# A change to a kernel

A Trainium2 kernel in Tile. Each change is traced through the code before it is run; then its result is given, and at the end why.

## The inputs

From the reference program:

~~~python
D_MODEL = 1024
BATCH = 1
SEQ = 512
DEPTH = 1
CHUNK = 64
N_MEM = 256
EPS = 1e-6
NEG_INF = -1e30
N_NORMS = 6
BRANCH_DIM = D_MODEL // 2
N_BRANCH = 3
HEAD_DIM = 64
A_Q_HEADS = BRANCH_DIM // HEAD_DIM
A_KV_HEADS = 2
A_GROUP = A_Q_HEADS // A_KV_HEADS
A_Q_DIM = A_Q_HEADS * HEAD_DIM
A_KV_DIM = A_KV_HEADS * HEAD_DIM
WINDOW = 128
WINDOW_CHUNKS = WINDOW // CHUNK
ATT_BLOCK = 128
SGU_CHUNK = 128
SGU_GROUPS = 4
SGU_DIM = BRANCH_DIM
SGU_GROUP_DIM = SGU_DIM // SGU_GROUPS
POOL_WINDOWS = (2, 4, 8, 16)
POOL_GROUPS = 4
POOL_DIM = BRANCH_DIM
POOL_GROUP_DIM = POOL_DIM // POOL_GROUPS
IN_SIZES = (A_Q_DIM, A_KV_DIM, A_KV_DIM, SGU_DIM, SGU_DIM, POOL_DIM, N_BRANCH * D_MODEL)
IN_DIM = A_Q_DIM + 2 * A_KV_DIM + 2 * SGU_DIM + POOL_DIM + N_BRANCH * D_MODEL
MEM_HEADS = 4
MEM_HEAD_DIM = 128
MEM_DIM = MEM_HEADS * MEM_HEAD_DIM
D_FF = 4 * D_MODEL
kernel_name = "hybrid_gated_parallel_streaming_trunk"
_drawn_inputs = setup_inputs
def setup_inputs(seed: int = 0) -> dict:
    key = jax.random.key(seed)
    ks = jax.random.split(key, 20)
    f32 = jnp.float32
    def dense(k, shape, fan_in):
        return jax.random.normal(k, shape, f32) * (fan_in ** -0.5)
    return {
        "x": jax.random.normal(ks[0], (BATCH, SEQ, D_MODEL), f32),
        "mem": jax.random.normal(ks[1], (BATCH, N_MEM, D_MODEL), f32),
        "g_norm": 1.0 + 0.1 * jax.random.normal(ks[2], (DEPTH, N_NORMS, D_MODEL), f32),
        "g_mem": 1.0 + 0.1 * jax.random.normal(ks[3], (DEPTH, D_MODEL), f32),
        "w_in": dense(ks[4], (DEPTH, D_MODEL, IN_DIM), D_MODEL),
        "attn_sinks": 0.5 * jax.random.normal(ks[5], (DEPTH, A_Q_HEADS), f32),
        "w_spatial": dense(ks[6], (DEPTH, SGU_GROUPS, SGU_CHUNK, SGU_CHUNK), SGU_CHUNK),
        "b_spatial": 1.0 + 0.1 * jax.random.normal(ks[7], (DEPTH, SGU_GROUPS, SGU_CHUNK), f32),
        "g_sgu": 1.0 + 0.1 * jax.random.normal(ks[8], (DEPTH, SGU_DIM), f32),
        "w_pool": dense(ks[9], (DEPTH, POOL_GROUPS, POOL_GROUP_DIM, POOL_GROUP_DIM), POOL_GROUP_DIM),
        "pool_scale": 1.0 + 0.1 * jax.random.normal(ks[10], (DEPTH, POOL_DIM), f32),
        "w_branch": dense(ks[11], (DEPTH, N_BRANCH, BRANCH_DIM, D_MODEL), BRANCH_DIM),
        "w_out": dense(ks[12], (DEPTH, D_MODEL, D_MODEL), D_MODEL),
        "w_q_mem": dense(ks[13], (DEPTH, D_MODEL, MEM_DIM), D_MODEL),
        "w_kv_mem": dense(ks[14], (DEPTH, D_MODEL, 2 * MEM_DIM), D_MODEL),
        "w_o_mem": dense(ks[15], (DEPTH, MEM_DIM, D_MODEL), MEM_DIM),
        "w_up": dense(ks[16], (DEPTH, D_MODEL, D_FF), D_MODEL),
        "w_down": dense(ks[17], (DEPTH, D_FF, D_MODEL), D_FF),
    }
def setup_inputs(seed=0):
    import zlib
    import numpy as np
    out = dict(_drawn_inputs(seed))
    spreads = {}
    factors = {'attn_sinks': 23.983}
    for name, (base, spread) in spreads.items():
        noise = np.random.default_rng([zlib.crc32(name.encode()), seed]).standard_normal(out[name].shape)
        drawn = base * np.exp(spread * noise) if base else spread * noise
        out[name] = __import__('jax').numpy.asarray(drawn.astype(out[name].dtype))
    for name, factor in factors.items():
        out[name] = (out[name] * factor).astype(out[name].dtype)
    return out
~~~

## The kernel

This version passes the check below. Parts that the changes do not touch are left out, as marked.

~~~python
import math
from contextlib import ExitStack
import numpy as np
import concourse.bass as bass
import concourse.tile as tile
from concourse import mybir
from concourse._compat import with_exitstack
F32 = mybir.dt.float32
F32R = mybir.dt.float32r
AF = mybir.ActivationFunctionType
ALU = mybir.AluOpType
AX = mybir.AxisListType
P = 128
D = 1024
S = 512
NT = S // P
KD = D // P
HALF = 256
M = 256
EPS = 1e-6
NEG = -8e30
NSLOT, NHALF, NBIG = 29, 9, 8
NRING = 6
WARM = 10
LAG = 2
FILL0 = 2
AHEAD = 4
UPK, UP0 = 4, 5
NPAIR = (2, 4, 4, 4)
FIRST = (0, 4, 12, 20, 28)
T_Q = 0
T_K = T_Q + 4
T_V = T_K + 1
T_SV = T_V + 1
T_SU = T_SV + 4
T_PC = T_SU + 4
T_GATE = T_PC + 4
T_BR = T_GATE + 24
T_OUT = T_BR + 12
T_QM = T_OUT + 8
T_KM = T_QM + 4
T_VM = T_KM + 4
T_OM = T_VM + 4
T_UP = T_OM + 4
T_DN = T_UP + 32
START = (T_K, T_V, T_Q)
N_W = T_DN + 32
C_ID, C_MA, C_M0, C_RC = 0, 128, 384, 640
C_N = 672
V_G, V_GM, V_PS = 0, 48, 56
V_N = 60
@with_exitstack
def trunk(ctx: ExitStack, tc: tile.TileContext, xT, xt0, memT, wst, cst, vec, rows, wsp, wpl, out):
    nc = tc.nc
    tn = ctx.enter_context(tc.tile_pool(name="tn", bufs=1))
    per = ctx.enter_context(tc.tile_pool(name="per", bufs=1))
    wp = ctx.enter_context(tc.tile_pool(name="wp", bufs=1))
    sl = ctx.enter_context(tc.tile_pool(name="sl", bufs=1))
    cp = ctx.enter_context(ExitStack())
    pp = cp.enter_context(tc.tile_pool(name="pp", bufs=8, space=bass.MemoryType.PSUM))
    cs = per.tile([P, C_N], F32, name="cs")
    vc = per.tile([P, 64], F32, name="vc")[:, :V_N]
    ident = cs[:, C_ID:C_ID + P]
    ones = tn.tile([P, 1], F32, name="ones")
    mhalf = tn.tile([P, 4], F32, name="mhalf")
    def slot(name, dt=F32, shape=None):
        return sl.tile(shape or [P, S], dt, name=name, tag="slot", bufs=NSLOT)
    late, extra = [], []
    def half(name):
        return late[1].tile([P, HALF], F32, name=name, tag="half", bufs=NHALF)
    def tiny(name, bufs=3):
        return tn.tile([P, 4], F32, name=name, tag=name, bufs=bufs)
    def pair(name, shape=None):
        return slot(name + "h", F32R, shape), slot(name + "l", F32R, shape)
    def pair_of(pool, name):
        return tuple(pool.tile([P, S], F32R, name=name + z, tag="act", bufs=2 * KD) for z in "hl")
    def bank(name="ps"):
        return pp.tile([P, 512], F32, name=name, tag="ps")
    keep = tc.keep_in_program_order
    def mm(*args, **kw):
        keep(nc.tensor.matmul(*args, **kw))
    def turn(o, i):
        keep(nc.tensor.transpose(o, i, ident))
    wdma = {}
    nparts = [0]
    def parts_of(name, shape=None):
        nparts[0] += 1
        more = nparts[0] % (NRING + len(extra))
        pool, n = (extra[more], 1) if more < len(extra) else (wp, NRING)
        return tuple(pool.tile(shape or [P, 1024], F32R, name=f"w{c}{name}", tag=f"w{c}", bufs=n) for c in ("hi", "lo"))
    nraw = [0]
    def wraw(i):
        nraw[0] += 1
        pool = late[0] if len(extra) > 1 and nraw[0] % 2 else wp
        return pool.tile([P, 1024], F32, name=f"wraw{i}", tag="wraw", bufs=2)
    def wtiles(i):
        return wraw(i), *parts_of(i)
    def wtile(i, fence=()):
        raw, hi, lo = wtiles(i)
        wdma[i] = nc.sync.dma_start(raw, wst[i]).ins
        with ExitStack() as c:
            for ins in fence:
                c.enter_context(tc.issue_after(ins))
            split(hi, lo, raw)
        return hi, lo
    def after(i, dst, src):
        with tc.issue_after(wdma[i]):
            nc.sync.dma_start(dst, src)
    def free(ins):
        return ins
    def split(hi, lo, src, order=free):
        return (order(nc.scalar.copy(hi, src)).ins,
                order(nc.vector.tensor_tensor(lo, src, hi.bitcast(F32), op=ALU.subtract)).ins)
    def split_scaled(hi, lo, src, g, order=free):
        order(nc.scalar.activation(hi, src, AF.Identity, scale=g))
        order(nc.vector.scalar_tensor_tensor(lo, src, g, hi.bitcast(F32), op0=ALU.mult, op1=ALU.subtract))
    def mm3(o, a, b, first, last):
        mm(o, lhsT=a[0], rhs=b[0], start=first, stop=False)
        mm(o, lhsT=a[0], rhs=b[1], start=False, stop=False)
        mm(o, lhsT=a[1], rhs=b[0], start=False, stop=last)
    def blk(w, j, n=P):
        return tuple(z[:, j * n:(j + 1) * n] for z in w)
    def cut(act, lo, hi):
        return tuple(z[:, lo:hi] for z in act)
    def halfcut(hf):
        return hf * HALF, (hf + 1) * HALF
    def gemm(w, act, j0, nk, ps, lo=0, hi=S):
        for k in range(nk):
            mm3(ps, blk(w, j0 + k), cut(act[k], lo, hi), k == 0, k == nk - 1)
    def sqacc(sacc, src, first, n, eng=None, order=free):
        if first:
            order(nc.scalar.activation(sacc, src, AF.Square))
        else:
            sq = half("sq") if n == HALF else slot("sq")
            order(nc.scalar.activation(sq, src, AF.Square))
            order((eng or nc.vector).tensor_tensor(sacc, sacc, sq, op=ALU.add))
    class Rstd:
        def __init__(self, sacc, n, dim=D):
            self.t = n // P
            ps = bank()
            for i in range(self.t):
                mm(ps[:, i:i + 1], lhsT=sacc[:, i * P:(i + 1) * P], rhs=ones, start=True, stop=True)
            ms, self.rs = tiny("ms"), tiny("rs", 4)
            nc.vector.tensor_scalar(ms[:, :self.t], ps[:, :self.t], 1.0 / dim, EPS, op0=ALU.mult, op1=ALU.add)
            nc.gpsimd.tensor_tensor(self.rs[:, :self.t], ms[:, :self.t], mhalf[:, :self.t], op=ALU.pow)
        def spread(self):
            ps = bank()
            for i in range(self.t):
                mm(ps[:, i * P:(i + 1) * P], lhsT=self.rs[:, i:i + 1].broadcast_to([P, P]), rhs=ident,
                   start=True, stop=True)
            return ps[:, :self.t * P]
        def copied(self):
            n = self.t * P
            t = half("rb") if n == HALF else slot("rb")
            self.end = nc.vector.tensor_copy(t, self.spread()).ins
            return t
    with ExitStack() as c1:
        a = c1.enter_context(tc.tile_pool(name="a", bufs=1))
        def whole(name, dt=F32, shape=None):
            return a.tile(shape or [P, 4, HALF], dt, name=name, tag="s", bufs=8)
        rows2 = [a.tile([P, 2, S], F32, name=f"xr{i}", tag="wq", bufs=4) for i in range(4)]
# ... lines 162 to 170 left out
        sink = tn.tile([P, 8], F32, name="sink")
# ... lines 172 to 196 left out
        def block(i, w=None, fence=()):
            ps = bank()
            gemm(w or wtile(i, fence), xg, 0, KD, ps)
            return ps
        def scaled(ps, name):
            t = slot(name)
            nc.vector.tensor_tensor(t, ps, rb0, op=ALU.mult)
            return t
# ... lines 205 to 213 left out
        def slot1(name, dt=F32, shape=None):
            return a.tile(shape or [P, S], dt, name=name, tag="slot1", bufs=4)
# ... lines 216 to 224 left out
        def quad(name, dt=F32R):
            return a.tile([P, 4, S], dt, name=name, tag="y", bufs=4)
        yah, yal = quad("yah"), quad("yal")
        nsink = tn.tile([P, 8], F32, name="nsink")
# ... lines 229 to 233 left out
        def products(n):
            ks = max(n - 1, 0) * P
            ps = {(h, bp): bank() for bp in range(2) for h in range(2)}
            for b in range(4):
                for x, y, z in ((0, 0, 0), (0, 1, 1), (1, 0, 2)):
                    for h in range(2):
                        r = slice(h * 64, (h + 1) * 64)
                        mm(ps[h, b // 2][:, b % 2 * 256:(b % 2 + 1) * 256], lhsT=q[b][x][r, n * P:(n + 1) * P],
                           rhs=kk[y][r, ks:ks + 256], start=z == 0, stop=z == 2)
            for h in range(2):
                raws[2 * n + h] = [ps[h, bp] for bp in range(2)]
        def scores(i):
# ... lines 246 to 255 left out
            sk = sink[:, 4 * h:4 * h + 4]
            nc.vector.scalar_tensor_tensor(ng, mx, -0.125, nsink[:, 4 * h:4 * h + 4], op0=ALU.mult, op1=ALU.min)
            maxed[i] = nc.vector.tensor_tensor(es, sk, ng, op=ALU.add).ins
            for b in range(4):
                z = prob[i][:, b, :]
                nc.scalar.activation(z, z, AF.Exp, bias=ng[:, b:b + 1], scale=0.125, accum_out=den[:, b:b + 1])
            exps.append(nc.scalar.activation(es, es, AF.Exp).ins)
            stats[i] = es, den, rd
        def normalised(i):
            es, den, rd = stats[i]
            nc.vector.tensor_tensor(den, den, es, op=ALU.add)
            nc.vector.reciprocal(rd, den)
            for b in range(4):
                z = prob[i][:, b, :]
                nc.scalar.activation(z, z, AF.Identity, scale=rd[:, b:b + 1])
        def turned(i):
            n, h = units[i]
            ptr[i] = tuple(whole(f"t{i}{z}", F32R, [P, 2, S]) for z in "hl")
            for kb in range(2 if n else 1):
                pt = bank()
                for b in range(4):
                    turn(pt[:, b * P:(b + 1) * P], prob[i][:, b, kb * P:(kb + 1) * P])
                ends[i] = split(*(z[:, kb, :] for z in ptr[i]), pt)
        def mixed(i):
            n, h = units[i]
            r = slice(h * 64, (h + 1) * 64)
            ks = max(n - 1, 0)
            po = bank()
            nb = 2 if n else 1
            for kb in range(nb):
                mm3(po, (vh[:, ks + kb, :], vl[:, ks + kb, :]), tuple(z[:, kb, :] for z in ptr[i]), kb == 0, kb == nb - 1)
            po4 = po[r].rearrange("p (b i) -> p b i", b=4)
            split(yah[r, :, n * P:(n + 1) * P], yal[r, :, n * P:(n + 1) * P], po4)
        def fence(j):
            i = j - FILL0 - AHEAD
            if i >= 0:
                return exps[min(i, len(exps) - 1)], maxed[min(i, len(exps) - 1)]
            return qend if j > 1 else (r0.end,)
        ssv = tn.tile([P, NT], F32, name="ssv")
        vn, wsv = [], []
        def vgate(t):
            if not wsv:
                wsv.extend(wtile(T_SV + i, fence(8 + i)) for i in range(4))
            ps = bank()
            for k in range(KD):
                mm3(ps, cut(xg[k], t * P, (t + 1) * P), blk(wsv[k // 2], k % 2, 512), k == 0, k == KD - 1)
            vn.append(ps)
        def vgelu(t):
            gv = slot1(f"gv{t}")
            nc.scalar.activation(gv, vn[t], AF.Gelu_apprx_tanh, scale=r0.rs[:, t:t + 1])
            nc.scalar.activation(slot("sq"), gv, AF.Square, accum_out=ssv[:, t:t + 1])
            vn[t] = gv
        c, u = quad("c", F32), quad("u", F32)
        def into(z, g, i, j):
            nc.vector.tensor_tensor(z[:, g, :], block(i, None, fence(j)), rb0, op=ALU.mult)
# ... lines 311 to 323 left out
        fill = [lambda g=g: into(c, g, T_PC + g, g) for g in range(4)] + [
            lambda g=g: into(u, g, T_SU + g, 4 + g) for g in range(4)] + [lambda t=t: vgate(t) for t in range(NT)]
        for i in range(len(units) + LAG):
            if i == 0:
                for _ in range(FILL0):
                    fill.pop(0)()
            if i < len(units):
                if i % 2 == 0:
                    products(i // 2)
                scores(i)
            if 1 <= i <= len(units):
                normalised(i - 1)
            if i >= LAG:
# ... lines 337 to 365 left out
        def sub(o, p, q):
            nc.vector.tensor_tensor(o, p, q, op=ALU.subtract)
        def add(o, p, q):
            nc.vector.tensor_tensor(o, p, q, op=ALU.add)
        def mul(o, p, q):
            nc.vector.tensor_tensor(o, p, q, op=ALU.mult)
        def each(y):
            return [tuple(z[:, b, :] for z in y) for b in range(4)]
        ys = {0: each((yah, yal))}
        ncr = tn.tile([P, NT], F32, name="nrs")
        nc.vector.tensor_scalar_mul(ncr, r0.rs, -1.0)
        xs = {i: tuple(whole(f"x{i}{z}", F32R) for z in "hl") for i in (5, 7, 6, 3)}
        def quarters(j):
            lo, hi = rows2[j], rows2[2 + j]
            with tc.issue_after(exps[-1]):
                for i in range(2):
                    for r, k in ((lo, 2 * j + i), (hi, 4 + 2 * j + i)):
                        nc.scalar.activation(r[:, i, :], r[:, i, :], AF.Identity, scale=vc[:, V_G + k:V_G + k + 1])
            a0, a1, b0, b1 = lo[:, :, :HALF], lo[:, :, HALF:], hi[:, :, :HALF], hi[:, :, HALF:]
            def cast(i, src, sign=None):
                h, l = (z[:, 2 * j:2 * j + 2, :] for z in xs[i])
                if sign:
                    split_scaled(h, l, src, sign)
                else:
                    split(h, l, src)
# ... lines 391 to 397 left out
            cast(3, b0)
        def block_of(i, j, tb):
            t = slice(tb * P, (tb + 1) * P)
            if i in xs:
                return tuple(z[:, j, t] for z in xs[i])
            hf, k = {1: (0, j), 2: (0, 4 + j), 4: (1, 4 + j)}[i]
            return tuple(z[:, hf * HALF + tb * P:hf * HALF + (tb + 1) * P] for z in xg[k])
        wq, sg, acc, pss = {}, {}, {}, {}
        def quarter(n, ab, of="wq"):
            got = []
            for pp in range(2):
                t = (a.tile([P, 1024], F32, name=f"wq{ab}", tag="wq", bufs=4) if of == "wq" else wraw(f"q{ab}"))
                nc.sync.dma_start(t, wst[T_GATE + 8 * n + 2 * ab + pp])
                got.append(t)
            return got
        def gathered(n):
            wq[0], wq[1] = quarter(n, 0), quarter(n, 1)
        def plus(q, n, ab):
            for pp in range(2):
                nc.gpsimd.dma_start(q[pp], wst[T_GATE + 8 * n + 2 * ab + pp], accum_op=ALU.add)
        def gready(n, i):
# ... lines 419 to 441 left out
            if i == 5:
                plus(wq[0], n, 3)
                plus(wq[1], n, 3)
            if i == 4 and n < 2:
                gathered(n + 1)
            return ws
        GROUP = {1: "y", 6: "y", 7: "y", 4: "y", 5: "z", 3: "z", 2: "x"}
        AT = {1: (0, 0), 2: (0, 0), 6: (0, 1), 3: (0, 1), 7: (1, 1), 4: (1, 0)}
        def gproduct(n, i, ws):
            for tb in range(2):
                g = GROUP[i]
                if i in (1, 5, 2):
                    pss[g, tb] = bank()
                ps = pss[g, tb]
                for j in range(4):
                    x1, w1 = block_of(i, j, tb), cut(ws[j // 2], j % 2 * 512, j % 2 * 512 + 512)
                    for z, (p1, q1) in enumerate(((0, 0), (0, 1), (1, 0))):
                        mm(ps, lhsT=x1[p1], rhs=w1[q1], start=i in (1, 5, 2) and j == 0 and z == 0,
                           stop=j == 3 and z == 2, skip_group_check=i not in (1, 5, 2))
                if i == 5:
                    continue
                hf, cc = AT[i]
                t = 2 * hf + tb
                if i in (1, 6, 7, 4):
                    sg[t, cc] = (slot1 if cc == hf else slot)(f"g{t}{cc}")
                z = sg[t, cc]
                if i in (1, 6, 7):
                    nc.scalar.copy(z, ps)
                if i == 2:
                    add(z, z, ps)
                if i == 7:
                    add(z, z, pss["z", tb])
                if i == 3:
                    add(z, z, ps)
                if i in (2, 3, 4, 7):
                    nc.scalar.activation(z, ps if i == 4 else z, AF.Sigmoid, scale=(ncr if cc else r0.rs)[:, t:t + 1])
                    if n == 0:
                        mul(acc[t, cc], acc[t, cc], z)
        def bunit(n, cc, t, ws):
            ps = bank()
            for b in range(4):
                mm3(ps, cut(ys[n][b], t * P, (t + 1) * P), cut(ws[b // 2], b % 2 * 512, b % 2 * 512 + 512), b == 0, b == 3)
            if n == 0:
                acc[t, cc] = slot(f"acc{t}{cc}")
                nc.scalar.copy(acc[t, cc], ps)
            else:
                z = sg[t, cc]
                mul(z, z, ps)
                add(acc[t, cc], acc[t, cc], z)
        def bready(n, cc):
            return [wtile(T_BR + 4 * n + 2 * cc + p) for p in range(2)]
        def spatial():
            yb = quad("ybh"), quad("ybl")
            ys[1] = each(yb)
            for g in range(4):
                ps = bank()
                for n in range(NT):
                    mm(ps[:, n * P:(n + 1) * P], lhsT=vn[n][:, g * P:(g + 1) * P], rhs=wsT[:, g, :], start=True, stop=True)
                t = slot(f"sp{g}")
                nc.vector.tensor_tensor(t.rearrange("p (n i) -> p n i", n=NT), ps.rearrange("p (n i) -> p n i", n=NT),
                                        bsp[:, g:g + 1, :].broadcast_to([P, NT, P]), op=ALU.add)
                mul(t, t, u[:, g, :])
                split(*ys[1][g], t)
        def pooled():
            ps = [bank() for _ in range(4)]
            for g in range(4):
                mm(ps[g], lhsT=wpool[:, g, :], rhs=c[:, g, :], start=True, stop=True)
            yc = quad("ych"), quad("ycl")
            ys[2] = each(yc)
            for g in range(4):
                split_scaled(*ys[2][g], ps[g], vc[:, V_PS + g:V_PS + g + 1])
        mg = []
        def merged(hf):
            if not mg:
                mg.extend(pair(f"mg{k}") for k in range(KD))
            for k in range(0, KD, 2):
                pt = bank()
                for kk2 in range(2):
                    for tb in range(2):
                        turn(pt[:, kk2 * HALF + tb * P:kk2 * HALF + (tb + 1) * P],
                             acc[2 * hf + tb, k // 4][:, (k % 4 + kk2) * P:(k % 4 + kk2 + 1) * P])
                for kk2 in range(2):
                    nc.scalar.copy(cut(mg[k + kk2], *halfcut(hf))[0], pt[:, kk2 * HALF:(kk2 + 1) * HALF])
                for kk2 in range(2):
                    hi, lo = cut(mg[k + kk2], *halfcut(hf))
                    end = nc.vector.tensor_tensor(lo, pt[:, kk2 * HALF:(kk2 + 1) * HALF], hi.bitcast(F32),
                                                  op=ALU.subtract).ins
            return end
        G = [1, 5, 2, 6, 7, 4, 3]
        steps = [("B", 0, 0), ("B", 0, 1), ("S",), ("P",)] + [("G", 0, i) for i in G] + [("G", 1, i) for i in G] + [
            ("B", 1, 0), ("B", 1, 1)] + [("G", 2, i) for i in G] + [("E", 0), ("E", 1)]
        got = {}
        def prepare(st):
            if st == ("B", 0, 1):
                quarters(0)
                for t in range(NT):
                    nc.vector.scalar_tensor_tensor(vn[t], vn[t], rsv[:, t:t + 1], gsg, op0=ALU.mult, op1=ALU.mult)
            if st == ("S",):
                quarters(1)
                gathered(0)
            if st[0] == "B":
                return bready(*st[1:])
            if st[0] == "G":
                return gready(*st[1:])
            if st[0] == "E":
                return bready(2, st[1])
        for n in range(-2, len(steps)):
            if n + 2 < len(steps):
                got[n + 2] = prepare(steps[n + 2])
            if n < 0:
                continue
            st = steps[n]
            if st[0] == "B":
                for t in range(NT):
                    bunit(*st[1:], t, got[n])
            if st[0] == "S":
                spatial()
            if st[0] == "P":
                pooled()
            if st[0] == "G":
                gproduct(*st[1:], got[n])
        e = got[len(steps) - 2], got[len(steps) - 1]
        for t in range(NT):
            for cc in range(2):
                bunit(2, cc, t, e[cc])
                if (t, cc) == (2, 0):
                    merged(0)
    late.append(ctx.enter_context(tc.tile_pool(name="late", bufs=1)))
    extra.append(late[0])
    x, xend = {}, {}
    def gvec(i, k):
        return vc[:, V_G + i * KD + k:V_G + i * KD + k + 1]
    def rstd(ss, name):
        ms, rs = tiny("ms")[:, 0:1], tiny(name, NT)[:, 0:1]
        nc.vector.scalar_tensor_tensor(ms, ss[:, 0:1], EPS, ss[:, 1:2], op0=ALU.add, op1=ALU.add)
        nc.gpsimd.tensor_tensor(rs, ms, mhalf[:, 0:1], op=ALU.pow)
        return rs
    def squares(ss, c, src):
        nc.scalar.activation(slot("sq"), src, AF.Square, scale=1.0 / 32, accum_out=ss[:, c:c + 1])
    def residual(t, ss, yg):
        rs = rstd(ss, "ry")
        for c in range(2):
            xend[t] = nc.vector.scalar_tensor_tensor(x[t][c], yg[c], rs, x[t][c], op0=ALU.mult, op1=ALU.add).ins
    def factor(t):
        ss = tiny("sx")
        for c in range(2):
            squares(ss, c, x[t][c])
        return rstd(ss, "rx")
    def by_channel(hf, dst, gi):
        for k in range(0, KD, 2):
            pt = bank()
            for j in range(2):
                for tb in range(2):
                    turn(pt[:, j * HALF + tb * P:j * HALF + (tb + 1) * P],
                         x[2 * hf + tb][k // 4][:, (k % 4 + j) * P:(k % 4 + j + 1) * P])
            for j in range(2):
                nc.scalar.activation(cut(dst[k + j], *halfcut(hf))[0], pt[:, j * HALF:(j + 1) * HALF], AF.Identity,
                                     scale=gvec(gi, k + j))
            for j in range(2):
                hi, lo = cut(dst[k + j], *halfcut(hf))
                nc.vector.scalar_tensor_tensor(lo, pt[:, j * HALF:(j + 1) * HALF], gvec(gi, k + j), hi.bitcast(F32),
                                               op0=ALU.mult, op1=ALU.subtract)
    with ExitStack() as c2:
        m = c2.enter_context(tc.tile_pool(name="m", bufs=1))
        late.append(m)
        def big(name, dt=F32, shape=None):
            return m.tile(shape or [P, 4, HALF], dt, name=name, tag="big", bufs=NBIG)
        ssm = half("ssm")
        mh = [(big(f"mh{i}", F32R), big(f"ml{i}", F32R)) for i in range(2)]
        mx = [tuple(z[:, k % 4, :] for z in mh[k // 4]) for k in range(KD)]
        mt = {}
        def fetched(k):
            mt[k] = half(f"mt{k}")
            nc.gpsimd.dma_start(mt[k], memT[k * P:(k + 1) * P, :])
        def memory(k):
            if k + 4 < KD:
                fetched(k + 4)
            split_scaled(*mx[k], mt[k], vc[:, V_GM + k:V_GM + k + 1])
            sqacc(ssm, mt[k], k == 0, M, nc.gpsimd)
        for k in range(4):
            fetched(k)
        def grow(name, at):
            g = big(name, F32, [P, 1024])
            nc.gpsimd.dma_start(g, rows[0:1, at:at + 1024].broadcast_to([P, 1024]))
            return g
        g1, ygs, sss = grow("g1", 2056), {}, {}
        wout = {}
        yg0 = [big(f"yg{i}", F32, [P, 2, S]) for i in range(2)]
        def projected(c, t):
            ps = bank()
            for k in range(KD):
                mm3(ps, cut(mg[k], t * P, (t + 1) * P), blk(wout[c, k // 2], k % 2, 512), k == 0, k == KD - 1)
            if c == 0:
                sss[t] = tiny("sy", NT)
            squares(sss[t], c, ps)
            ygs[t, c] = slot("yg") if c else yg0[t // 2][:, t % 2, :]
            mul(ygs[t, c], ps, g1[:, c * 512:(c + 1) * 512])
            if c:
                residual(t, sss[t], (ygs[t, 0], ygs[t, 1]))
# ... lines 641 to 664 left out
        def keys(h):
            ps = bank()
            gemm(wtile(T_KM + h), mx, 0, KD, ps[:, :M], 0, M)
            t = half("kt")
            nc.vector.tensor_tensor(t, ps[:, :M], rbm, op=ALU.mult)
            kend.append(split(*(z[:, h % 2, :] for z in km[h // 2]), t))
# ... lines 671 to 677 left out
        rsc = [tn.tile([P, NT], F32, name=f"rsc{i}") for i in range(2)]
# ... lines 679 to 682 left out
        def act(name, shape=None, dt=F32R):
            return m.tile(shape or [P, S], dt, name=name, tag="act", bufs=2 * KD)
        def queries(*hs):
            w, ps = [wtile(T_QM + h) for h in hs], [bank() for h in hs]
            for k in range(KD):
                for z, p in zip(w, ps):
                    mm3(p, blk(z, k), xm[k], k == 0, k == KD - 1)
            for h, p in zip(hs, ps):
                qm[h] = pair(f"qm{h}")
                qend[h] = split(*qm[h], p)
        def mscores(h):
# ... lines 694 to 697 left out
            for i in range(2):
# ... lines 699 to 703 left out
                for j in range(2):
                    nc.scalar.activation(s[:, j, :], ps[:, j, :], AF.Exp, bias=ng[:, j:j + 1],
                                         scale=rsc[0][:, 2 * i + j:2 * i + j + 1], accum_out=den[:, j:j + 1])
                nc.vector.reciprocal(rd, den)
                mul(s, s, rd.unsqueeze(2).broadcast_to([P, 2, M]))
        def values(t):
            if not wvm:
                wvm.extend(wtile(T_VM + i, ()) for i in range(4))
            ps = bank()
            for k in range(KD):
                mm3(ps, cut(mx[k], t * P, (t + 1) * P), blk(wvm[k // 2], k % 2, 512), k == 0, k == KD - 1)
            vm[t] = pair(f"vm{t}")
            split_scaled(*vm[t], ps, rm.rs[:, t:t + 1])
        def mturned(h):
            for kb in range(2):
                pt = bank()
                for t in range(NT):
                    turn(pt[:, t * P:(t + 1) * P], sx[h][t // 2][:, t % 2, kb * P:(kb + 1) * P])
                ptm[h, kb] = (act(f"p{h}{kb}h"), act(f"p{h}{kb}l")) if h < 2 else pair(f"p{h}{kb}")
                split(*ptm[h, kb], pt)
        def mmixed(h):
            po = bank()
            for kb in range(2):
                mm3(po, cut(vm[kb], h * P, (h + 1) * P), ptm[h, kb], kb == 0, kb == 1)
            om[h] = act(f"om{h}h"), act(f"om{h}l")
            oend[h] = split(*om[h], po)
# ... lines 730 to 773 left out
    with ExitStack() as c3:
        f = c3.enter_context(tc.tile_pool(name="f", bufs=1))
        dr = c3.enter_context(tc.tile_pool(name="dr", bufs=1, space=bass.MemoryType.DRAM))
        rel = {}
        def sub(o, p, q):
            nc.vector.tensor_tensor(o, p, q, op=ALU.subtract)
        def add(o, p, q):
            nc.vector.tensor_tensor(o, p, q, op=ALU.add)
        def relu2(ps, i, lo, hi):
            r, j = divmod(i, 4)
            if r not in rel:
                rel[r] = f.tile([P, 4, S], F32, name=f"r{r}", tag="r", bufs=2)
            z = rel[r][:, j, lo:hi]
            nc.scalar.activation(z, ps[:, :hi - lo], AF.Relu)
            nc.scalar.activation(z, z, AF.Square)
        def whole(name):
            return f.tile([P, 1024], F32, name=name, tag="q", bufs=4)
        qs = {}
        def tiles_of(g, ab):
            n = NPAIR[g] // 2
            at = T_DN + FIRST[g] + (2 * ab[0] + ab[1]) * n
            return range(at, at + n)
        def loads(g, *quarters):
            for ab in quarters:
                qs[g, ab] = []
                for pp, i in enumerate(tiles_of(g, ab)):
                    q = wraw(f"q{ab}") if ab[0] else whole(f"q{ab[0]}{ab[1]}")
                    qs[g, ab].append(q)
                    wdma[i] = nc.sync.dma_start(q, wst[i]).ins
                    if ab == (0, 1):
                        nc.gpsimd.dma_start(q, wst[tiles_of(g, (1, 1))[pp]], accum_op=ALU.add)
# ... lines 805 to 822 left out
        xd = dr.tile([S, D], F32, name="xd")
# ... lines 824 to 826 left out
        rq, rq32 = (tn.tile([P, NT], F32, name=z) for z in ("rq", "rq32"))
        for t in range(NT):
            rx = factor(t)
            nc.vector.tensor_tensor(rq[:, t:t + 1], rx, rx, op=ALU.mult)
        nc.vector.tensor_scalar_mul(rq32, rq, 1.0 / 32)
        cp.close()
        p3 = c3.enter_context(tc.tile_pool(name="p3", bufs=1, space=bass.MemoryType.PSUM))
        def held(name):
            return p3.tile([P, 512], F32, name=name, tag=name)
        def up(i, w):
            ps = held("t0")
            gemm(w, xf, 0, KD, ps)
            relu2(ps, i, 0, S)
        xs = {5: [cut(xf[j], HALF, S) for j in range(4)]}
        def quarters():
            def joined(hf, c, t):
                for j in range(4):
                    h, l = cut(xf[4 * c + j], *halfcut(hf))
                    add(t[:, j, :], h.bitcast(F32), l.bitcast(F32))
                return t
            def room(name, tag, bufs):
                return f.tile([P, 4, HALF], F32, name=name, tag=tag, bufs=bufs)
            def new(i):
                h, l = (f.tile([P, 4, HALF], F32R, name=f"xs{i}{z}", tag="xs", bufs=6) for z in "hl")
                xs[i] = [(h[:, j, :], l[:, j, :]) for j in range(4)]
                return h, l
            a21, a22 = joined(1, 0, room("x21", "s", 2)), joined(1, 1, room("x22", "q", 4))
            sub(a22, a22, a21)
            a11 = joined(0, 0, room("x11", "q", 4))
            sub(a21, a11, a21)
            split(*new(7), a21)
            for j in range(4):
                split(*xs[5][j], a22[:, j, :])
            add(a11, a11, a22)
            split_scaled(*new(6), a11, -1.0)
            for j in range(4):
                for part in cut(xf[4 + j], *halfcut(0)):
                    sub(a11[:, j, :], a11[:, j, :], part.bitcast(F32))
            split(*new(3), a11)
        def two_ready(i):
            w0, w1 = (wraw(T_UP + i + j) for j in range(2))
            for j, w in enumerate((w0, w1)):
                nc.sync.dma_start(w, wst[T_UP + i + j])
            l, r = slice(0, 512), slice(512, 1024)
            got = {}
            def cast(src, *ps):
                for n, p in enumerate(ps):
                    got[p] = cut(part, 512 * (p in (2, 6, 3)), 512 * (p in (2, 6, 3)) + 512)
                at = 512 * (ps[0] == 6)
                split(*(cut(part, at, at + src.shape[-1])), src)
            part = parts_of("u1")
            cast(w0, 1, 2)
            add(w0[:, l], w0[:, l], w1[:, l])
            part = parts_of("u5")
            cast(w0[:, l], 5)
            add(w1[:, l], w1[:, l], w1[:, r])
            add(w0[:, l], w0[:, l], w1[:, r])
            cast(w0[:, l], 6)
            part = parts_of("u7")
            cast(w1, 7, 3)
            add(w0[:, r], w0[:, l], w0[:, r])
            part = parts_of("u4")
            cast(w0[:, r], 4)
            return got
        def two(i, ws):
            r, j = divmod(i, 4)
            if r not in rel:
                rel[r] = f.tile([P, 4, S], F32, name=f"r{r}", tag="r", bufs=2)
            z = rel[r]
            c11, c12, c21, c22 = (z[:, j + c, h * HALF:(h + 1) * HALF] for h in range(2) for c in range(2))
            xa = {1: [cut(xf[k], 0, HALF) for k in range(4)], 2: [cut(xf[4 + k], 0, HALF) for k in range(4)],
                  4: [cut(xf[4 + k], HALF, S) for k in range(4)], **xs}
            y, x2, z5 = (held(n)[:, :HALF] for n in ("v0", "t1", "v1"))
            def one(p, ps):
                first = p in (1, 2, 5)
                for k in range(4):
                    w1, a1 = blk(ws[p], k), xa[p][k]
                    for n, (q1, q2) in enumerate(((0, 0), (0, 1), (1, 0))):
                        mm(ps, lhsT=w1[q1], rhs=a1[q2], start=first and k == 0 and n == 0, stop=k == 3 and n == 2,
                           skip_group_check=not first)
            one(1, y)
            nc.scalar.copy(c11, y)
            one(2, x2)
            add(c11, c11, x2)
            nc.scalar.activation(c11, c11, AF.Relu)
            one(5, z5)
            nc.scalar.copy(c22, z5)
            one(6, y)
            nc.scalar.copy(c12, y)
            one(3, z5)
            add(c12, c12, z5)
            one(7, y)
            add(c22, c22, y)
            def rest():
                one(4, y)
                nc.scalar.activation(c21, y, AF.Relu)
                nc.scalar.activation(z[:, j, :], z[:, j, :], AF.Square)
                nc.scalar.activation(z[:, j + 1, :], z[:, j + 1, :], AF.Relu, scale=-1.0)
                nc.scalar.activation(z[:, j + 1, :], z[:, j + 1, :], AF.Square)
            return rest
        acc, sums = {}, {}
        def halves(g, a):
            n = NPAIR[g]
            r, j = divmod(FIRST[g] + a * n, 4)
            return rel[r][:, j:j + n, :HALF], rel[r][:, j:j + n, HALF:]
        def parts(g, src, name):
            act = tuple(z[:, :NPAIR[g], :] for z in parts_of(f"a{name}", [P, 4, HALF]))
            if name == 6:
                split_scaled(*act, src, -1.0)
            else:
                split(*act, src)
            return act
        def ready(g, i):
            def new(name):
                sums[g, name] = f.tile([P, 4, HALF], F32, name=name, tag="s", bufs=2)[:, :NPAIR[g], :]
                return sums[g, name]
            def plus(ab, of):
                for q, i in zip(qs[g, ab], tiles_of(g, of)):
                    nc.gpsimd.dma_start(q, wst[i], accum_op=ALU.add)
            a0, a1 = halves(g, 0)
            if i == 1:
                first, second = a0, (0, 0)
            if i == 7:
                first, second = new("s3"), (0, 1)
                sub(first, a0, a1)
            if i > 1 and i != 7:
                b0, b1 = halves(g, 1)
            if i == 5:
                first, second = new("s1"), (0, 0)
                sub(first, b1, a1)
            if i == 6:
                first, second = sums[g, "s1"], (0, 0)
            if i == 4:
                first, second = b1, (0, 0)
            if i == 3:
                first, second = sums[g, "s1"], (1, 1)
                sub(first, first, b0)
            if i == 2:
                first, second = b0, (1, 0)
            if i in (2, 3):
                loads(g, second)
            act, ws = parts(g, first, i), []
            if i == 5:
                add(first, first, a0)
            for q in qs[g, second]:
                w = parts_of(f"b{i}")
                split(*w, q)
                ws.append(w)
            if i in (1, 5, 6):
                plus((0, 0), {1: (0, 1), 5: (1, 1), 6: (1, 0)}[i])
            return act, ws
        BANKS = {1: "y", 7: "y", 6: "y", 4: "y", 5: "z", 3: "z", 2: "y"}
        ADDED = {1: ((0, 0, 1), (0, 1, -1)), 7: ((0, 1, 1),), 6: ((0, 1, -1), (1, 1, -1)), 4: ((1, 0, 1),),
                 5: ((1, 1, -1),), 3: ((0, 1, -1),), 2: ((0, 0, 1),)}
        banks = {}
        def product(g, i, act, ws, between=None):
            for tb in range(2):
                if tb and between:
                    between()
                name = BANKS[i] + str(tb)
                new = i in (1, 5, 2)
                if new:
                    banks[name] = held(name)
                ps = banks[name]
                for j in range(NPAIR[g]):
                    w1, w2 = tuple(z[:, j, tb * P:(tb + 1) * P] for z in act), cut(ws[j // 2], j % 2 * 512, j % 2 * 512 + 512)
                    for n, (q1, q2) in enumerate(((0, 0), (0, 1), (1, 0))):
                        mm(ps, lhsT=w1[q1], rhs=w2[q2], start=new and j == 0 and n == 0,
                           stop=j == NPAIR[g] - 1 and n == 2, skip_group_check=not new)
                for hf, c, sign in ADDED[i]:
                    if (hf, c, tb) not in acc:
                        acc[hf, c, tb] = slot(f"c{hf}{c}{tb}")
                        nc.scalar.activation(acc[hf, c, tb], ps, AF.Identity, scale=float(sign))
                    else:
                        (add if sign > 0 else sub)(acc[hf, c, tb], acc[hf, c, tb], ps)
        xt, gy, eh = {}, [], []
        def down(act, ws):
            finish = None
            for t in range(NT):
                hf, tb = divmod(t, 2)
                got, last = [], t == NT - 1
                order = keep if t >= NT - 2 else free
                for lo, hi in ((0, 512), (512, 896), (896, 1024)) if last else ((0, 512), (512, 1024)):
                    n, c = hi - lo, lo // 512
                    ps = held(("v0", "v1", "y0", "y1", "z0", "z1", "t0", "t1", "v0")[2 * t + len(got)])[:, :n]
                    for j in range(4):
                        mm3(ps, cut(act[j], t * P, (t + 1) * P), cut(ws[j], lo, hi), j == 0, j == 3)
                    yv = acc[hf, c, tb][:, lo - 512 * c:hi - 512 * c]
                    if hi == D:
                        gain(got[0], order)
                    order(nc.vector.tensor_tensor(yv, yv, ps, op=ALU.add))
                    s2 = tiny("s2")[:, 0:1]
                    nc.scalar.activation(slot("sq")[:, :n], yv, AF.Square, scale=rq32[:, t:t + 1], accum_out=s2)
                    got.append((lo, hi, yv, slot("yg")[:, :n], s2))
                    if finish and lo == 0:
                        finish()
                finish = ended(t, got, order)
            finish()
        def gain(part, order):
            lo, hi, yv, yg, _ = part
            c = lo // 512
            order(nc.vector.tensor_tensor(yg, yv, gy[c][:, lo - 512 * c:hi - 512 * c], op=ALU.mult))
        def ended(t, got, order):
            rs, rr, ms = tiny("rst", 2)[:, 0:1], tiny("rr", 2)[:, 0:1], tiny("m2")[:, 0:1]
            order(nc.vector.scalar_tensor_tensor(ms, got[0][4], EPS, got[1][4], op0=ALU.add, op1=ALU.add))
            gain(got[1], order)
            if len(got) > 2:
                m2, ms = ms, tiny("m2")[:, 0:1]
                order(nc.vector.tensor_tensor(ms, got[2][4], m2, op=ALU.add))
            nc.gpsimd.tensor_tensor(rs, ms, mhalf[:, 0:1], op=ALU.pow)
            if len(got) > 2:
                gain(got[2], order)
            def finish():
                order(nc.vector.tensor_tensor(rr, rs, rq[:, t:t + 1], op=ALU.mult))
                for lo, hi, yv, yg, _ in got:
                    order(nc.vector.scalar_tensor_tensor(yv, yg, rr, xt[t][:, lo:hi], op0=ALU.mult, op1=ALU.add))
                    if hi % 512 == 0:
                        hf, tb = divmod(t, 2)
                        nc.sync.dma_start(out[t * P:(t + 1) * P, hi - 512:hi], acc[hf, hi // 512 - 1, tb])
            return finish
        steps = [("M", 0, 1), ("U", 5), ("M", 0, 5), ("M", 0, 7), ("M", 0, 6), ("V", 6), ("M", 0, 4), ("M", 0, 3), ("M", 0, 2)]
        for g in range(1, 4):
            u = FIRST[g] + 4
            steps += [("V", u), ("M", g, 1), ("V", u + 2), ("M", g, 7), ("V", u + 4), ("M", g, 5), ("M", g, 6), ("V", u + 6),
                      ("M", g, 4), ("M", g, 3), ("M", g, 2)]
        steps += [("D",)]
        def prepare(st):
            if st[0] == "U":
                return wtile(T_UP + st[1])
            if st[0] == "V":
                return two_ready(st[1])
            if st[0] == "D":
                gy.extend(slot(f"gy{c}") for c in range(2))
                for c in range(2):
                    nc.sync.dma_start(gy[c], rows[0:1, 1032 + c * 512:1032 + (c + 1) * 512].broadcast_to([P, 512]))
                ws = [wtile(T_DN + FIRST[4] + j) for j in range(4)]
                for t in range(NT):
                    xt[t] = whole(f"xt{t}")
                    nc.sync.dma_start(xt[t], xd[t * P:(t + 1) * P, :])
                return ws
            if st[0] == "M":
                g, i = st[1:]
                got = ready(g, i)
                if i == 4 and g < 3:
                    loads(g + 1, (0, 0), (0, 1))
                return got
        got, rest = {}, None
        for n in range(2):
            got[n] = prepare(steps[n])
        for n, st in enumerate(steps):
            if st[0] == "U":
                up(st[1], got.pop(n))
                quarters()
            elif st[0] == "V":
                rest = two(st[1], got.pop(n))
            elif st[0] == "M":
                product(st[1], st[2], *got.pop(n), rest)
                if rest and steps[n - 1][1] >= FIRST[4]:
                    for j in range(2):
                        i = steps[n - 1][1] + j
                        eh.append(pair(f"e{i}"))
                        split(*eh[-1], rel[7][:, i - FIRST[4], :])
                rest = None
            else:
                down(eh, got.pop(n))
            if n + 2 < len(steps):
                got[n + 2] = prepare(steps[n + 2])
def _stationary(w, cols):
    k = w.shape[0] // P
    return [np.ascontiguousarray(w[:, c].reshape(k, P, P).transpose(1, 0, 2)).reshape(P, k * P) for c in cols]
def _stream(w_in, w_branch, w_out, w_q_mem, w_kv_mem, w_o_mem, w_up, w_down):
    r = np.arange
    blocks = lambda o, n: [r(o + i * P, o + (i + 1) * P) for i in range(n)]
    heads = [np.concatenate([r(b * 64, b * 64 + 64), r((4 + b) * 64, (4 + b) * 64 + 64)]) for b in range(4)]
    moving = lambda w: [np.ascontiguousarray(w[2 * i * P:2 * (i + 1) * P].reshape(2, P, 512).transpose(1, 0, 2))
                        .reshape(P, 1024) for i in range(4)]
    two = lambda w, k, c: np.concatenate([w[(k + j) * P:(k + j + 1) * P, c * 512:(c + 1) * 512] for j in range(2)], axis=1)
    t = _stationary(w_in, heads + blocks(512, 2))
    t += moving(w_in[:, 1280:1792])
    t += _stationary(w_in, blocks(768, 4))
    t += _stationary(w_in, blocks(1792, 4))
    for n in range(3):
        w = w_in[:, 2304 + n * D:2304 + (n + 1) * D]
        t += [two(w, 4 * a + 2 * p, c) for a in range(2) for c in range(2) for p in range(2)]
    for n in range(3):
        wb = w_branch[n]
        if n == 0:
            wb = wb[np.concatenate(heads)]
        t += [two(wb, 2 * p, c) for c in range(2) for p in range(2)]
    t += [two(w_out, 2 * p, c) for c in range(2) for p in range(4)]
    t += _stationary(w_q_mem, blocks(0, 4))
    t += _stationary(w_kv_mem, blocks(0, 4))
    t += moving(w_kv_mem[:, 512:])
    t += [two(w_o_mem, 2 * p, c) for c in range(2) for p in range(2)]
    t += _stationary(w_up, blocks(0, 32))
    t += [two(w_down, FIRST[g] + NPAIR[g] * a + 2 * p, c) for g in range(4) for a in range(2) for c in range(2)
          for p in range(NPAIR[g] // 2)]
    t += [w_down[i * P:(i + 1) * P] for i in range(FIRST[4], 32)]
    return np.stack(t)
def _constants():
    c = np.zeros((P, C_N), np.float32)
    c[:, C_ID:C_ID + P] = np.eye(P)
    q = np.arange(P)[:, None] // 64
    k = np.arange(256)[None, :] // 64
    c[:, C_MA:C_MA + 256] = np.where((k <= q + 2) & (k >= q), 0.0, NEG)
    c[:, C_M0:C_M0 + 256] = np.where(k <= q, 0.0, NEG)
    c[:, C_RC:C_RC + 16] = 1.0 / (np.arange(16) + 1.0)
    return c
def kernel(**inputs):
    import concourse.bacc as bacc
    from concourse.bass_utils import run_bass_kernel_spmd
    v = {k: np.asarray(a) for k, a in inputs.items()}
    cols = lambda a: a.reshape(-1, P).T
    w = {k: v[k][0] for k in ("w_in", "w_branch", "w_out", "w_q_mem", "w_kv_mem", "w_o_mem", "w_up", "w_down")}
    arrays = {
        "xT": np.ascontiguousarray(v["x"][0].T),
        "xt0": np.ascontiguousarray(v["x"][0]),
        "memT": np.ascontiguousarray(v["mem"][0].T),
        "wst": _stream(**w),
        "cst": _constants(),
        "vec": np.ascontiguousarray(np.concatenate(
            [cols(v["g_norm"][0]), cols(v["g_mem"][0]), cols(v["pool_scale"][0])], axis=1)),
        "rows": np.concatenate([v["attn_sinks"][0], v["b_spatial"][0].reshape(-1), v["g_sgu"][0],
                                v["g_norm"][0, 5], v["g_norm"][0, 1], v["g_norm"][0, 3]])[None, :],
        "wsp": np.ascontiguousarray(v["w_spatial"][0].transpose(2, 0, 1)),
        "wpl": np.ascontiguousarray(v["w_pool"][0].transpose(1, 0, 2)),
    }
    nc = bacc.Bacc("TRN2", target_bir_lowering=False, num_devices=1)
    args = [nc.dram_tensor(k, a.shape, mybir.dt.from_np(a.dtype), kind="ExternalInput").ap()
            for k, a in arrays.items()]
    args.append(nc.dram_tensor("out", (S, D), F32, kind="ExternalOutput").ap())
    with tile.TileContext(nc) as tc:
        trunk(tc, *args)
    r = run_bass_kernel_spmd(nc, [arrays], core_ids=[0])
    return r.results[0]["out"][None]
~~~

## The check

Each version is built for the chip and then run in the instruction-level simulator with its race detector on. The run must end, and the outputs must be finite and agree with the reference within bounds. A version can fail by a data race, a semaphore race, a deadlock, NaN or inf, wrong values, a read of memory that it has not written, or a refusal by the build. The simulator fills memory that was never written with NaN and refuses most reads of bytes that still belong to an earlier tile. Tile gives a tile its slot at its first write; tiles of one tag take their slots in the order in which the code first writes them, while other ready work may be reordered; a deadlock over slots is found when the kernel is built.

## Change 1, to the kernel above

~~~diff
--- before.py
+++ after.py
@@ -546,8 +546,9 @@
             if st[0] == "E":
                 return bready(2, st[1])
         for n in range(-2, len(steps)):
-            if n + 2 < len(steps):
-                got[n + 2] = prepare(steps[n + 2])
+            for i in range(n + 1, min(n + 3, len(steps))):
+                if i not in got and (i == n + 1 or steps[i][0] != "M" or steps[i][1] == 0 or steps[i][2] != 5):
+                    got[i] = prepare(steps[i])
             if n < 0:
                 continue
             st = steps[n]
@@ -909,6 +910,7 @@
             one(2, x2)
             add(c11, c11, x2)
             nc.scalar.activation(c11, c11, AF.Relu)
+            nc.scalar.activation(c11, c11, AF.Square)
             one(5, z5)
             nc.scalar.copy(c22, z5)
             one(6, y)
@@ -917,12 +919,12 @@
             add(c12, c12, z5)
             one(7, y)
             add(c22, c22, y)
+            nc.scalar.activation(z[:, j + 1, :], z[:, j + 1, :], AF.Relu, scale=-1.0)
+            nc.scalar.activation(z[:, j + 1, :], z[:, j + 1, :], AF.Square)
             def rest():
                 one(4, y)
                 nc.scalar.activation(c21, y, AF.Relu)
-                nc.scalar.activation(z[:, j, :], z[:, j, :], AF.Square)
-                nc.scalar.activation(z[:, j + 1, :], z[:, j + 1, :], AF.Relu, scale=-1.0)
-                nc.scalar.activation(z[:, j + 1, :], z[:, j + 1, :], AF.Square)
+                nc.scalar.activation(c21, c21, AF.Square)
             return rest
         acc, sums = {}, {}
         def halves(g, a):
@@ -981,14 +983,14 @@
         banks = {}
         def product(g, i, act, ws, between=None):
             for tb in range(2):
-                if tb and between:
-                    between()
                 name = BANKS[i] + str(tb)
                 new = i in (1, 5, 2)
                 if new:
                     banks[name] = held(name)
                 ps = banks[name]
                 for j in range(NPAIR[g]):
+                    if between and not tb and j == NPAIR[g] // 2:
+                        between()
                     w1, w2 = tuple(z[:, j, tb * P:(tb + 1) * P] for z in act), cut(ws[j // 2], j % 2 * 512, j % 2 * 512 + 512)
                     for n, (q1, q2) in enumerate(((0, 0), (0, 1), (1, 0))):
                         mm(ps, lhsT=w1[q1], rhs=w2[q2], start=new and j == 0 and n == 0,
@@ -1047,7 +1049,7 @@
         steps = [("M", 0, 1), ("U", 5), ("M", 0, 5), ("M", 0, 7), ("M", 0, 6), ("V", 6), ("M", 0, 4), ("M", 0, 3), ("M", 0, 2)]
         for g in range(1, 4):
             u = FIRST[g] + 4
-            steps += [("V", u), ("M", g, 1), ("V", u + 2), ("M", g, 7), ("V", u + 4), ("M", g, 5), ("M", g, 6), ("V", u + 6),
+            steps += [("V", u), ("M", g, 1), ("V", u + 2), ("M", g, 7), ("M", g, 5), ("V", u + 4), ("M", g, 6), ("V", u + 6),
                       ("M", g, 4), ("M", g, 3), ("M", g, 2)]
         steps += [("D",)]
         def prepare(st):
~~~

### Trace

**1. The hunks.**
- Hunk 1: the first steps loop now prepares index i in n+1..n+2 if it is not yet in `got`, with an exception for "M" steps. It touches `got` and the order of `prepare`.
- Hunk 2: in `two`, Square on `c11` is added directly after its Relu. It touches `rel[r]`, tag "r".
- Hunk 3: Relu(-1) and Square on `z[:, j+1, :]` move out of `rest` into `two`. `rest` now squares only `c21`.
- Hunk 4: in `product`, `between()` moves from the start of tb=1 to tb=0, j = NPAIR[g]//2. It touches PSUM tags y0, z0 and v0.
- Hunk 5: ("M", g, 5) and ("V", u+4) swap for g = 1..3. It touches the prepare order, tags "r", "s", "q", "wraw", "whi", "wlo", and the `eh` test.

**2. Hunk 1.** At n=-2, `range(-1, 1)` gives i = -1 and 0.
- For i=-1: -1 is not in `got` and i == n+1, so `prepare(steps[-1])` runs. `steps[-1]` is ("E", 1), which calls `bready(2, 1)`. That loads and splits tiles T_BR+10 and T_BR+11 into `got[-1]`.
- i=0 is then prepared. At n=-1, i=0 is skipped and i=1 is prepared.
- From there each n prepares n+2, because this list holds no "M" step. The real ("E", 1) is prepared again under its positive index.

The extra call is therefore two more `wtile` calls. Can they exhaust the slots? The hi and lo tiles are written by `split`, and `lo` also reads `hi`. No matmul reads `got[-1]`, so these tiles are released after their own split and hold no slot against a later reader. The raw tiles are released after their split as well.

The counters shift by 2. `nraw` keeps its parity. `nparts` advances by 2. While `extra` is empty every tile goes to `wp`. After `extra.append(late[0])` the modulus is at least 7, so the phase at which the bufs=1 pool is chosen moves. With one extra pool, any 7 consecutive `parts_of` calls still take six ring slots and one extra slot, so the capacity does not depend on the phase. `wraw` tests `len(extra) > 1`, so a second append may lie in lines left out; the same argument covers 8 calls. `wdma[T_BR+10]` is overwritten by the later call.

**3. Hunks 2 and 3, values.** The generator runs h outer and c inner:
- c11 = z[:, j, :HALF] and c12 = z[:, j+1, :HALF]
- c21 = z[:, j, HALF:] and c22 = z[:, j+1, HALF:]

The old Square on `z[:, j, :]` covered c11 and c21. Each is now squared once after its own Relu. `z[:, j+1, :]` is c12 and c22. Their last writes, `add(c12, c12, z5)` and `add(c22, c22, y)`, stand above the moved lines, and `one(4, y)` does not feed them. The values are unchanged. All added instructions are in-place SBUF activations on ScalarE, and Tile tracks their dependencies on `rel[r]`.

**4. Hunk 4, PSUM.** `one(4, y)` accumulates with `start` false into v0. The interrupted group is in y0 or z0, which is another tile in another bank. The Trainium skill, page "PSUM — Partial Sum Buffer", states that a first matmul clears the written-bits of its own bank only, so neither group disturbs the other. In the passing code `two` already leaves v0's chain and returns to it across other banks' matmuls.

Does the check object to a matmul inside another bank's open group? `products` alternates the two heads' banks with both groups open, and here the inserted matmuls carry `skip_group_check=True`. The trigger fires once: j=2 of 0..3 for g≥1, and j=1 of 0..1 for g=0. `one(4, y)` still waits on the read `add(c22, c22, y)`, which is traced earlier. `rest` now runs sooner in trace order, which does not harm any reader of `rel`.

**5. Hunk 5, who reads `rel` and when.** The new order per group is V u, M1, V u+2, M7, M5, V u+4, M6, V u+6, M4, M3, M2. Step n+2 is prepared after step n.

`ready(g, 5)` reads `b1 = halves(g, 1)[1]`. For g=1 these are blocks 8..11, that is `rel[2][:, 0:4, HALF:]`. With u = FIRST[1]+4 = 8:
- V 8 writes blocks 8 and 9. Its `rest` runs in M1.
- V 10 writes blocks 10 and 11. Its `rest`, which writes c21 = `rel[2][:, 2, HALF:]`, runs in the product of M7.

In the old order, positions ran V u+2 (2), M7 (3), V u+4 (4), M5 (5). M5 was prepared after position 3, so after that `rest`. In the new order M5 is at position 4 and is prepared after position 2, directly after `two(10)` returns and before M7's product calls `rest`.

The last loop still reads `got[n + 2] = prepare(steps[n + 2])`. The deferral for "M" steps with i=5 sits only in the first loop, where no "M" step exists.

So `sub(first, b1, a1)` is traced with `rel[2][:, 2, HALF:]` not yet written. `rel[2]` is created in `two(8)`, which with its `rest` writes rows 0 and 1. `two(10)` writes row 2 left (c11), row 3 left (c12) and row 3 right (c22). The only writer of row 2 right is `nc.scalar.activation(c21, y, AF.Relu)` in `rest`, and it comes after the read in trace order. Tile orders that pair as write-after-read, so the read comes first on every schedule.

**6. What those bytes hold.** Tag "r" has bufs=2. `FIRST[0]=0` and ("U", 5) show that `rel[0]` (blocks 0..3) and `rel[1]` (blocks 4..7) exist before this point. The early up-projections lie in lines left out. `rel[2]` is the third tile of the tag and takes the slot of `rel[0]`. Group 0 reads `rel[0]` in full: halves (0,0) cover blocks 0 and 1, and halves (0,1) cover blocks 2 and 3. The region row 2, columns 256..511, therefore still belongs to `rel[0]`. The simulator refuses such a read rather than returning NaN. The same pattern recurs for g=2 (`rel[4]`) and g=3 (`rel[6]`).

**7. Could the build fail earlier over slots?**
- Tag "r": V u+4 (V 12) creates `rel[3]`, which needs the slot of `rel[1]`. The last reader of `rel[1]` is `add(first, first, a0)` in `ready(1, 5)`, and it is still traced before `two(12)`.
- `whi`/`wlo` ring: M steps take 3 parts and V steps take 4. The live windows are now V+M7+M5 (4+3+3, with V's part "u4" held until `rest`), then M7, M5 and V. After V u+2, the parts of M7 (3) and M5 (3) plus "u4" need 7 slots. Earlier parts of V are freed by matmuls already traced. The old window after V u+2 held u4 + M7 (3) + V (4) = 8; in the new order u4 + M6 (3) + V u+6 (4) make the same 8 after V u+4, so the peak is unchanged. A prepared tile may also wait for matmuls that are traced later but use older tiles, so no cycle appears.
- Tag "s" (bufs=2): s3 and then s1, in the same order as before.
- Tag "q" and `plus`: the order M1, M7, M5, M6 is unchanged.

**8. The `eh` test.** For g=3, u=24. V 28 is followed by M6 and V 30 by M4. Both have `rest` set and `steps[n-1][1]` ≥ 28, which gives four `eh` pairs from `rel[7]`, each split after its `rest`. At M5 `rest` is None, so the test is skipped.

**9. Weighing.** Hunks 1 to 4 preserve values, and no slot cycle was found. The fault that is certain on every schedule is in step 5. `ready(1, 5)` reads `rel[2][:, 2, HALF:]` before `rest` writes it, and those bytes still belong to `rel[0]`. The forecast is a refused read of another tile's data, met before any NaN or wrong output.

Verdict before the run: it reads memory that it has not written, or goes out of bounds (chance of passing: 3 in 100).

### Result

The version read memory that it had not written, or went out of bounds.

~~~text
RuntimeError: Attempt to read data for sbuf tensor r2_5091 (id: 841) accessed memory that's potentially conflicting with
  - r0_4383 (line 786, id: 733)
~~~

## Trying a fix

Step 5 of the trace found this fault, and step 6 the refusal: the message's r2 is `rel[2]`, and r0, created at line 786, is `rel[0]`. A repair can prepare M5 after M7's product; moving the misplaced deferral to the last loop does so for every group.

~~~diff
--- before.py
+++ after.py
@@ -547,7 +547,6 @@
                 return bready(2, st[1])
         for n in range(-2, len(steps)):
-            for i in range(n + 1, min(n + 3, len(steps))):
-                if i not in got and (i == n + 1 or steps[i][0] != "M" or steps[i][1] == 0 or steps[i][2] != 5):
-                    got[i] = prepare(steps[i])
+            if n + 2 < len(steps):
+                got[n + 2] = prepare(steps[n + 2])
             if n < 0:
                 continue
@@ -1092,6 +1091,7 @@
             else:
                 down(eh, got.pop(n))
-            if n + 2 < len(steps):
-                got[n + 2] = prepare(steps[n + 2])
+            for i in range(n + 1, min(n + 3, len(steps))):
+                if i not in got and (i == n + 1 or steps[i][0] != "M" or steps[i][1] == 0 or steps[i][2] != 5):
+                    got[i] = prepare(steps[i])
 def _stationary(w, cols):
     k = w.shape[0] // P
~~~

In groups 1 to 3, `ready(g, 5)` is now traced after the `rest` that writes the missing quarter, and before `two(u + 4)` takes the older "r" slot. M5 and V u+4 are then prepared together, with 3 and 4 parts, so 7 pairs are live, below the old peak of 8. The first loop no longer prepares `steps[-1]`. Slot order in the left-out lines and the `between()` inside an open group remain small risks. Chance of passing: 90 in 100.

The patched version passed the check.

The run confirms that the refused read is gone and no second fault shows; it was not run on a chip. The patch cures the fault and keeps the swap, but gives up one step of lead for M5's `prepare`. "For every group" is false: `steps[i][1] == 0` exempts group 0, so only groups 1 to 3 are deferred; in group 0, M5 comes before M7 and no "V" step stands before it. Hunks 2, 3 and 4 passed only together and are not proven singly.

## Why change 1 failed

The rule comes from the code and the message: a `prepare` traced before its producer reads what the slot held before, here the bytes of an earlier tile, and the simulator refuses them. Before the change, ("V", u + 4) stood between M7 and M5 and put M5's `prepare` after `rest`.

By the code a chip would be harmed too (not run): `s1` would take stale values and pass them to products 5, 6 and 3.

The trace in hindsight. Step 5 decided it, and step 6 forecast the form of the refusal. Harmless slips remain. Step 5 calls the Relu on `c21` the only writer of row 2 right: `nc.scalar.activation(c21, c21, AF.Square)` in `rest` writes it too, also after the read. Step 4 says "y0 or z0", as does step 1's list: only M1, M7, M6 and M4 follow a "V" step, so it is always y0. Step 7 says "M steps take 3 parts": group 0 takes 2.

Steps 2, 6 and 7 rested partly on left-out lines (`extra`, the early up-projections). The failing run reached the simulator, so its slot doubts in steps 2 and 7 were settled by the build; the open-group doubt in step 4 was settled by the patched version's pass. The patched version drops the extra `prepare(steps[-1])` of step 2, and its pass shows that the new prepare order also finds its slots.

To carry over. When steps are reordered in a loop that prepares two steps ahead and defers part of a step's writes to a callback, list for each moved step what its `prepare` reads and check that the deferred write is traced first. Check also that a new deferral condition sits in the loop whose steps it names.
